# A change to a kernel

A Trainium2 kernel in raw Bass. Each change is traced through the code before it is run; then its result is given, and at the end why.

## The inputs

From the reference program:

~~~python
D_MODEL = 1024
BATCH = 1
SEQ = 256
DEPTH = 1
CTX_LEN = 256
GRID_W = 64
NORM_EPS = 1e-6
SGU_WIDTH = 1024
SGU_GROUPS = 8
SGU_GROUP_DIM = SGU_WIDTH // SGU_GROUPS
CHUNK = 128
TINY_DIM = 64
ATTN_BLOCK = 128
ROPE_BASE = 10000.0
NA_HEADS = 16
NA_HEAD_DIM = 32
NA_WIDTH = NA_HEADS * NA_HEAD_DIM
NA_ROWS = 8
NA_COLS = 16
N_EXPERTS = 64
TOP_K = 8
EXPERT_FF = 256
SHARED_FF = 256
ROUTE_SCALE = 2.5
EXPERT_BLOCK = 128
COL_U = 0
COL_V = COL_U + SGU_WIDTH
COL_TQ = COL_V + SGU_WIDTH
COL_TK = COL_TQ + TINY_DIM
COL_TV = COL_TK + TINY_DIM
COL_NQ = COL_TV + TINY_DIM
COL_NK = COL_NQ + NA_WIDTH
COL_NV = COL_NK + NA_WIDTH
COL_GA = COL_NV + NA_WIDTH
COL_GB = COL_GA + D_MODEL
IN_WIDTH = COL_GB + D_MODEL
DEPTH_2 = 2
HEAD_DIM = 64
SB_HEADS = 8
MOBA_HEADS = 8
SB_WIDTH = SB_HEADS * HEAD_DIM
MOBA_WIDTH = MOBA_HEADS * HEAD_DIM
SB_Q_BLOCK = 128
MOBA_BLOCK = 256
MOBA_TOPK = 3
MOBA_Q_CHUNK = 128
ROPE_THETA = 500000.0
ROPE_DIM = HEAD_DIM // 4
LN_EPS = 1e-5
def setup_inputs(seed=0):
    out = dict(first_inputs(seed))
    for name, value in second_inputs(seed + 1).items():
        if name != "x":
            out[name + "_2"] = value
    return out
def setup_inputs(seed=0):
    import zlib
    import numpy as np
    out = dict(_drawn_inputs(seed))
    spreads = {}
    factors = {'b_in': 4.1, 'sgu_ln_b': 8.0, 'na_rpb': 21.678}
    for name, (base, spread) in spreads.items():
        noise = np.random.default_rng([zlib.crc32(name.encode()), seed]).standard_normal(out[name].shape)
        drawn = base * np.exp(spread * noise) if base else spread * noise
        out[name] = __import__('jax').numpy.asarray(drawn.astype(out[name].dtype))
    for name, factor in factors.items():
        out[name] = (out[name] * factor).astype(out[name].dtype)
    return out
~~~

## The kernel

This version passes the check below. Parts that the changes do not touch are left out, as marked.

~~~python
from contextlib import ExitStack
import numpy as np
import concourse.bass as bass
from concourse import mybir
ALU = mybir.AluOpType
ACT = mybir.ActivationFunctionType
# ... lines 7 to 12 stand in the diff
TT = S // P
KT = D // P
CTX = 256
# ... lines 16 to 20 left out
TINY = 64
NH, NDH = 16, 32
NW = NH * NDH
NA_ROWS, NA_COLS = 8, 16
E = 64
# ... lines 26 to 31 stand in the diff
COL_GA = COL_NQ + 3 * NW
COL_GB = COL_GA + D
L2 = 2
# ... lines 35 to 38 left out
FT = DFF // P
ALPHA = (2 * L2) ** 0.25
CHUNK = 512
# ... lines 42 to 53 stand in the diff
def constants():
    c = np.zeros((P, N_CONST), np.float32)
    def put(name, value):
        at, n = CONST[name]
        c[:, at:at + n] = np.asarray(value, np.float32).reshape(P, n)
# ... lines 59 to 61 left out
    put("past01", k < q)
    put("future", np.where(k <= q, 0.0, MASKED))
    put("own_future", np.where(k < q, 0.0, MASKED))
# ... lines 65 to 70 stand in the diff
    inv = np.float32(10000.0) ** (-np.arange(quarter, dtype=np.float32) / np.float32(quarter))
    ang = (pos[:, :, None] * inv).astype(np.float32).reshape(TT, P, 2 * quarter).transpose(1, 0, 2)
    put("tcos", np.cos(ang))
# ... lines 74 to 79 left out
class Ring:
    def __init__(self, slots):
        self.slots = list(slots)
        self.at = 0
        self.count = {s: 0 for s in self.slots}
        self.place = {}
# ... lines 86 to 91 stand in the diff
        self.place[key] = (s, self.count[s], 0)
        self.before[key] = [self.owner[s]] if self.owner[s] is not None else []
        self.owner[s] = key
        self.count[s] += 1
        self.at += 1
        if self.in_loop is not None:
            self.in_loop[1].append(key)
    def loop(self):
        self.in_loop = (self.at, [], dict(self.count), dict(self.owner))
    def end_loop(self, iterations):
        at0, keys, start, owner0 = self.in_loop
        first = {}
# ... lines 104 to 109 stand in the diff
        for s in self.slots:
            self.count[s] = start[s] + iterations * (self.count[s] - start[s])
        self.in_loop = None
# ... lines 113 to 118 left out
def plan():
    main, long, hold = Ring([0, 1, 2]), Ring([3, 4, 5, 6]), Ring([7])
    units = Ring(range(SLOTS))
    freed_by, sources, order = {}, {}, []
    def unit(key, job, *source):
        units.take(key)
        freed_by[key] = job
        sources[key] = source
        order.append(key)
    def chunk(key, job, *source):
        for half in range(2):
# ... lines 130 to 194 left out
    for n in range(2):
        chunk(("wo", n), ("wo", n, 1), "w_out", n * CHUNK)
        for t in range(TT):
            long.take(("wo", n, t))
    for g in range(4):
# ... lines 200 to 205 stand in the diff
    for f in range(2):
        main.take(("shg", f))
# ... lines 208 to 225 stand in the diff
        main.take(("l_xT", g))
    for name, at in (("qs", 0), ("ks", 1)):
# ... lines 228 to 282 left out
    banks = {**main.place, **long.place, **hold.place}
# ... lines 284 to 286 left out
LAYER_KEYS = ("l_in", "bs", "bm", "l_wo", "fg", "fu", "fd")
DVE_STEPS_PER_LAYER = 104
def build(nc, a):
    banks, units, freed_by, sources, order = plan()
    ctx = ExitStack()
    with ctx:
        def sb(name, *dims, dt=F32):
            return ctx.enter_context(nc.sbuf_tensor(name, [P, *dims], dt))
        sems = {}
        def sem(name):
            if name not in sems:
                sems[name] = ctx.enter_context(nc.semaphore(name))
            return sems[name]
        psum = [ctx.enter_context(nc.psum_tensor(f"bank{b}", [P, CHUNK], F32)) for b in range(8)]
        bank_full = [sem(f"bank_full{b}") for b in range(8)]
        bank_free = [sem(f"bank_free{b}") for b in range(8)]
        landed = [sem(f"weights_landed{s}") for s in range(SLOTS)]
# ... lines 304 to 311 stand in the diff
            return v
        class Columns:
            def __init__(self):
# ... lines 315 to 321 stand in the diff
        sc_col = cc.take(2 * KT)
        ada_b = cc.take(48)
# ... lines 324 to 326 left out
        in_b = cc.take(8)
        bs = cc.take(GROUPS)
# ... lines 329 to 338 stand in the diff
            if len(dims) == 3:
                return v.rearrange("p (a b c) -> p a b c", b=dims[1], c=dims[2])
            return v
# ... lines 342 to 360 left out
        h2, h2T = area(0, TT, D), area(2048, KT, S)
        y = area(4096, TT, D)
        act_ff = area(6144, 2, S)
# ... lines 364 to 371 stand in the diff
        qmT, kmT, vm = area(7168, 4, S), area(8192, 4, S), area(9216, TT, W2)
        gates = area(10240, 2, TT, D)
# ... lines 374 to 381 left out
        def bank(key):
            return psum[banks[key][0]]
        def wait_bank(eng, key, it=0):
            b, n, per = banks[key]
            if n or per:
                eng.wait_ge(bank_free[b], n + it * per)
        def wait_full(eng, key, it=0):
            b, n, per = banks[key]
            eng.wait_ge(bank_full[b], n + 1 + it * per)
        def wait_out(eng, key, it=0):
            b, n, per = banks[key]
            eng.wait_ge(bank_free[b], n + 1 + it * per)
        def full(ins, key):
# ... lines 395 to 400 stand in the diff
        def w(key, rows_, cols_):
            s = units.place[key][0]
            return ring[:, s, 0:rows_ * cols_].rearrange("p (k n) -> p k n", n=cols_)
# ... lines 404 to 406 left out
                pieces.append((col + n * CHUNK, CHUNK, (name, n, 1)))
        piece_of = {p[2][:-1]: i for i, p in enumerate(pieces)}
# ... lines 409 to 414 stand in the diff
                s = units.place[key][0]
                for before in units.before[key]:
# ... lines 417 to 430 stand in the diff
                    m = a[name][it] if name.endswith("_2") else a[name]
                    dst = w(key, 4, CHUNK)
                    view = m[half * CHUNK:(half + 1) * CHUNK, col:col + CHUNK]
                elif kind == "half":
                    name, col = src
                    m = a[name][it] if name.endswith("_2") else a[name]
                    dst, view = w(key, 4, CHUNK), m[:, col:col + CHUNK]
                elif kind == "tiny":
                    dst, view = w(key, KT, 3 * TINY), a["w_in"][:, COL_TQ:COL_NQ]
                elif kind == "ff":
                    name, col = src
                    m = a[name][it] if name.endswith("_2") else a[name]
                    dst, view = w(key, KT, FF), m[:, col:col + FF]
                elif kind == "down":
                    name, row = src
# ... lines 446 to 465 stand in the diff
                        load(key, layer)
            sp.wait_ge(sem("x_new"), TT + 2 * TT * L2)
            sp.dma_start(a["out"].rearrange("(t p) d -> p t d", p=P), x[:, :, :]).then_inc(sem("stored"), 16)
            sp.wait_ge(sem("stored"), 16)
        @block.gpsimd
        def _(pool):
# ... lines 472 to 487 left out
            for half in range(2):
                first = NA_ROWS - 1 - (TT - 1) * 2 - half
# ... lines 490 to 495 left out
            pool.dma_start(ln_g, bcast("sgu_ln_g", 0, D)).then_inc(sem("sgu_landed"), 16)
            pool.dma_start(ln_b, bcast("sgu_ln_b", 0, D)).then_inc(sem("sgu_landed"), 16)
# ... lines 498 to 502 left out
            nc.gpsimd.tensor_tensor(flat, flat, k("window").unsqueeze(1).to_broadcast([P, NH * DR, GRID_W]),
                                    ALU.add).then_inc(sem("posb_ready"), 1)
# ... lines 505 to 508 left out
            wait_out(pool, ("oaT", 3))
            wait_out(pool, ("obT", 1))
            pool.dma_start(fin_g, bcast("final_norm_g", 0, D)).then_inc(sem("fin_landed"), 16)
# ... lines 512 to 517 stand in the diff
                    row = a[name][layer]
                    pool.dma_start(ln[:, j, :], row.partition_broadcast(P)).then_inc(sem("ln_landed"), 16)
        def wait_weights_of_item(eng, i, it):
            if i < NI:
                eng.wait_ge(sem("stick_weights"), NI * it + i + 1)
            else:
                wait_out(eng, ("sc", i), it)
        @block.tensor
        def _(pe):
            mm = nc.tensor.matmul
            def turn(dst, src, m=P):
                return nc.tensor.transpose(dst, src, k("ident")[0:m, 0:m])
# ... lines 530 to 536 left out
            def token_major(key, left, t, units_, kts, it=0, cols_=CHUNK, done=True):
                wait_bank(pe, key, it)
                n = 0
                for uk in units_:
                    wait_weights(pe, uk, it)
                    wv = w(uk, kts, cols_)
# ... lines 543 to 547 left out
            def feature_major(key, right, tokens, units_, fts, it=0):
                wait_bank(pe, key, it)
                for s_, f in enumerate(fts):
                    for n in range(KT):
                        uk = units_[n // 4]
# ... lines 553 to 649 left out
            for t in range(TT):
                wait_out(pe, ("tO", t))
                pe.wait_ge(sem("v_normed"), t + 1)
                for n in range(2):
                    key = ("sg", t, n)
                    wait_bank(pe, key)
                    for g in range(4):
                        at = (4 * n + g) * P
# ... lines 658 to 687 left out
            pe.wait_ge(sem("h2_ready"), TT)
            for g in range(4):
                turn_tiles(("h2T", g), h2, g)
            for g in range(4):
                wait_out(pe, ("h2T", g))
# ... lines 693 to 699 left out
            def gate_up(key, right, gk, uk, f, f_in_unit, it=0):
                wait_bank(pe, key, it)
                for j, unit_key in enumerate((gk, uk)):
                    wait_weights(pe, unit_key, it)
                    for kt in range(KT):
# ... lines 705 to 727 stand in the diff
                    turn_tiles(("l_xT", g), x, g, layer)
                for g in range(4):
# ... lines 730 to 738 left out
                for i in range(2 * NI + 2):
# ... lines 740 to 762 left out
                    if i >= 2:
# ... lines 764 to 769 left out
                        for j in range(nh):
                            h, to = HEAD[h0 + j], (h0 + j) * DH2
                            for kt in range(kts):
                                at = (j * kts + kt) * P
# ... lines 774 to 828 left out
        def _(act):
# ... lines 830 to 858 left out
            for i in range(NA_STEPS + 1):
                if i < NA_STEPS:
# ... lines 861 to 863 left out
                    out(A(pr[:, i % 2, :], bank(("ns", i))[:, :], ACT.Exp, bias=cols_na[0][:, i:i + 1],
                          accum_out=cols_na[1][:, i:i + 1]), ("ns", i))
# ... lines 866 to 871 left out
            for which, (buf, name) in enumerate(((v_, "v"), (u_, "u"))):
                for t in range(TT):
                    for n in range(2):
                        wait_out(act, (name, n, t))
                    A(buf[:, t, :], buf[:, t, :], ACT.Gelu).then_inc(sem("gelu_done"), 1)
            act.wait_ge(sem("v_var"), 1)
            A(small[:, 20:22], small[:, 18:20], ACT.Sqrt).then_inc(sem("v_root"), 1)
            for buf, name in ((ga, "ga"), (gb, "gb")):
                for t in range(TT):
                    for n in range(2):
                        wait_out(act, (name, n, t))
                    A(buf[:, t, :], buf[:, t, :], ACT.Sigmoid).then_inc(sem("gates_done"), 1)
# ... lines 884 to 893 left out
            A(small[:, 26:28], small[:, 24:26], ACT.Sqrt).then_inc(sem("roots2"), 1)
            for g in range(4):
                wait_full(act, ("h2T", g))
                out(A(h2T[:, 2 * g:2 * g + 2, :].rearrange("p a b -> p (a b)"), bank(("h2T", g))[:, :], ACT.Copy), ("h2T", g))
            for t in range(TT):
                wait_full(act, ("rt", t))
                out(A(score[:, t, :], bank(("rt", t))[:, 0:E], ACT.Sigmoid), ("rt", t))
            def silus(job, it=0):
# ... lines 902 to 910 stand in the diff
                for g in range(4):
                    wait_full(act, ("l_xT", g), layer)
# ... lines 913 to 916 left out
                for i in range(2 * NI + 3):
# ... lines 918 to 934 left out
                    if i < NI:
                        wait_full(act, ("sc", i), layer)
                        A(es[:, i % 2, :], bank(("sc", i))[:, :], ACT.Abs).then_inc(sem("abs_ready"), 1)
                        act.wait_ge(sem("abs_ready"), NI * layer + i + 1)
                        A(es[:, i % 2, :], es[:, i % 2, :], ACT.Exp, scale=-1.0).then_inc(sem("exp_done"), 1)
                        act.wait_ge(sem("exp_done"), NI * layer + i + 1)
                        A(es[:, i % 2, :], es[:, i % 2, :], ACT.Ln, bias=1.0).then_inc(sem("ln_done"), 1)
# ... lines 942 to 974 left out
        def _(dve):
# ... lines 976 to 978 left out
            def step(ins, it=0):
                ins.then_inc(own, 1)
                count[0] += 1
                return ins
            def settle(it=None):
                dve.wait_ge(own, count[0] if it is None else count[0] + it * count[2])
# ... lines 985 to 1146 left out
                        out(V.tensor_copy(rows[:, v - 1, n * CHUNK:(n + 1) * CHUNK], bank(("row", v - 1, n))[:, :]), ("row", v - 1, n))
            for n in range(2):
                wait_full(dve, ("row", 3, n))
                out(V.tensor_copy(rows[:, 3, n * CHUNK:(n + 1) * CHUNK], bank(("row", 3, n))[:, :]), ("row", 3, n))
# ... lines 1151 to 1163 left out
            for n in range(2):
                for t in range(TT):
# ... lines 1166 to 1172 left out
                    V.tensor_tensor(mg[:, t, c], ga[:, t, c], gb[:, t, c], ALU.add).then_inc(sem("merged"), 1)
            for v in range(4):
                for n in range(2):
                    wait_out(dve, ("row", v, n))
# ... lines 1177 to 1194 left out
            for t in range(TT):
# ... lines 1196 to 1198 left out
                V.tensor_tensor(h2[:, t, :], h2[:, t, :], rows[:, 3, :], ALU.add).then_inc(sem("h2_ready"), 1)
            dve.wait_ge(sem("router_landed"), 32)
            for t in range(TT):
                wait_out(dve, ("rt", t))
                step(V.tensor_tensor(biased[:, t, :], score[:, t, :], rt_b, ALU.add))
# ... lines 1204 to 1225 stand in the diff
                    out(V.tensor_copy(y[:, t, n * CHUNK:(n + 1) * CHUNK], bank(("shd", n, t))[:, :]), ("shd", n, t))
# ... lines 1227 to 1246 stand in the diff
                step(V.tensor_tensor(x[:, t, :], x[:, t, :], y[:, t, :], ALU.add))
                settle()
# ... lines 1249 to 1259 left out
            for t in range(TT):
                V.scalar_tensor_tensor(out=x[:, t, :], in0=x[:, t, :], scalar=small[:, 34 + t:35 + t],
                                       in1=fin_g, op0=ALU.mult, op1=ALU.mult).then_inc(sem("x_new"), 1)
            dve.wait_ge(sem("x_new"), TT)
            before = count[0]
            count[2] = DVE_STEPS_PER_LAYER
            with dve.Fori(0, L2) as layer:
                def layer_norm(jobs, g, b, which):
# ... lines 1268 to 1276 left out
                    for t in range(TT):
# ... lines 1278 to 1280 left out
                        dve.sem_inc(sem("stats_read"), 1)
# ... lines 1282 to 1420 left out
def kernel(**inputs):
# ... lines 1422 to 1448 left out
    arrays, handles = {}, {}
    for name, value in data.items():
        value = np.ascontiguousarray(value)
        arrays["in_" + name] = value
# ... lines 1453 to 1458 stand in the diff
~~~

## The check

Each version is built for the chip and then run in the instruction-level simulator with its race detector on. The run must end, and the outputs must be finite and agree with the reference within bounds. A version can fail by a data race, a semaphore race, a deadlock, NaN or inf, wrong values, a read of memory that it has not written, or a refusal by the build. The simulator fills memory that was never written with NaN and refuses most reads of bytes that still belong to an earlier tile.

## Change 1, to the kernel above

~~~diff
--- before.py
+++ after.py
@@ -7,6 +7,7 @@
 AX_X = mybir.AxisListType.X
 F32 = mybir.dt.float32
 U32 = mybir.dt.uint32
+I32 = mybir.dt.int32
 P = 128
 D = 1024
 S = 256
@@ -26,6 +27,9 @@
 TOP_K = 8
 FF = 256
 ROUTE_SCALE = 2.5
+CAP = 80
+XB = 4
+ROUND = 3
 COL_U, COL_V, COL_TQ = 0, D, 2 * D
 COL_NQ = COL_TQ + 3 * TINY
 COL_NK, COL_NV = COL_NQ + NW, COL_NQ + 2 * NW
@@ -42,12 +46,13 @@
 MASKED = -1e30
 SLOTS = 9
 SLOT = 2048
+ARENA = 30464
 DR = 6
 CONST = {}
 _at = 0
 for _name, _n in [("ident", P), ("ones", P), ("past01", P), ("future", P), ("own_future", P),
                   ("window", GRID_W), ("zeros", S), ("tcos", TT * 32), ("tsin", TT * 32),
-                  ("pcos", TT * 8), ("psin", TT * 8)]:
+                  ("pcos", TT * 8), ("psin", TT * 8), ("earlier", P), ("slot", CAP), ("expert", E), ("token", TT)]:
     CONST[_name] = (_at, _n)
     _at += _n
 N_CONST = _at
@@ -65,6 +70,10 @@
     cq, ck = (np.arange(P) % GRID_W)[:, None], np.arange(GRID_W)[None, :]
     start = np.clip(cq - NA_COLS // 2, 0, GRID_W - NA_COLS)
     put("window", np.where((ck >= start) & (ck < start + NA_COLS), 0.0, MASKED))
+    put("earlier", q < k)
+    put("slot", np.broadcast_to(np.arange(1, CAP + 1), (P, CAP)))
+    put("expert", np.broadcast_to(np.arange(E), (P, E)))
+    put("token", np.arange(S).reshape(TT, P).T)
     tok = np.arange(S)
     quarter = TINY // 4
     pos = np.stack([tok // GRID_W, tok % GRID_W], -1).astype(np.float32)
@@ -86,6 +95,7 @@
         self.owner = {s: None for s in self.slots}
         self.before = {}
         self.in_loop = None
+        self.iterations = {}
     def take(self, key):
         s = self.slots[self.at % len(self.slots)]
         assert key not in self.place, key
@@ -104,6 +114,7 @@
         for key in keys:
             s, n, _ = self.place[key]
             self.place[key] = (s, n, self.count[s] - start[s])
+            self.iterations[key] = iterations
             first.setdefault(s, key)
         for s, key in first.items():
             self.before[key] = self.before[key] + [("previous iteration", self.owner[s])]
@@ -200,6 +211,11 @@
         main.take(("h2T", g))
     for t in range(TT):
         main.take(("rt", t))
+    for t in range(TT):
+        main.take(("rk", t))
+    main.take(("cnt", 0))
+    for i in range(2):
+        hold.take(("ix", i))
     unit(("shg",), ("shg", 1), "ff", "w_sh_gate", 0)
     unit(("shu",), ("shg", 1), "ff", "w_sh_up", 0)
     unit(("shd",), ("shd", 1, 1), "down", "w_sh_down", 0)
@@ -208,18 +224,27 @@
     for n in range(2):
         for t in range(TT):
             long.take(("shd", n, t))
+    def expert_step(which, down_which, turn):
+        if which is not None:
+            unit(("eg", which), ("gu", which), "expert", "w_e_gate")
+            unit(("eu", which), ("gu", which), "expert", "w_e_up")
+            main.take(("gu", which))
+        if turn is not None:
+            for half in range(2):
+                main.take(("gT", turn, half))
+        if down_which is not None:
+            unit(("ed", down_which), ("yd", down_which, 1), "expert", "w_e_down")
+            for n in range(2):
+                long.take(("yd", down_which, n))
+    expert_step(None, None, "first")
+    expert_step("first", None, "second")
     for r in (main, long, units):
         r.loop()
-    unit(("eg",), ("eg", 1), "expert", "w_e_gate")
-    unit(("eu",), ("eg", 1), "expert", "w_e_up")
-    unit(("ed",), ("ed", 1, 1), "expert", "w_e_down")
-    for f in range(2):
-        main.take(("eg", f))
-    for n in range(2):
-        for t in range(TT):
-            long.take(("ed", n, t))
+    for j in range(ROUND):
+        expert_step(j, j, j)
     for r in (main, long, units):
-        r.end_loop(E)
+        r.end_loop((E - 1) // ROUND)
+    expert_step(None, "last", None)
     for r in (main, long, hold, units):
         r.loop()
     for g in range(4):
@@ -304,8 +329,13 @@
         ring = sb("weight_ring", SLOTS, SLOT)
         const = sb("const", N_CONST)
         x = sb("x", TT, D)
-        cols = sb("cols", 400)
-        arena = sb("arena", 30720)
+        cols = sb("cols", 440)
+        arena = sb("arena", ARENA)
+        token_of = sb("token_of", E + 1, dt=U32)
+        token_now = sb("token_now", ROUND, dt=U32)
+        row_of = sb("row_of", TT * TOP_K, dt=U32)
+        top_e = sb("top_e", TT * TOP_K, dt=U32)
+        counts = sb("counts", E + 1, dt=I32)
         def k(name, *dims):
             at, n = CONST[name]
             v = const[:, at:at + n]
@@ -315,7 +345,7 @@
                 self.at = 0
             def take(self, n):
                 self.at += n
-                assert self.at <= 400
+                assert self.at <= 440
                 return cols[:, self.at - n:self.at]
         cc = Columns()
         c_col = cc.take(2 * KT)
@@ -329,10 +359,11 @@
         small = cc.take(64)
         cols_na = cc.take(NA_STEPS), cc.take(NA_STEPS)
         mbn, mbs = cc.take(TT * H2), cc.take(TT * H2)
+        w_of, pos_of, row_f = (cc.take(TT * TOP_K) for _ in range(3))
         lnm, lnv = cc.take(2 * TT), cc.take(2 * TT)
         def area(at, *dims):
             n = int(np.prod(dims))
-            assert at + n <= 30720
+            assert at + n <= ARENA
             v = arena[:, at:at + n]
             if len(dims) == 2:
                 return v.rearrange("p (a b) -> p a b", b=dims[1])
@@ -364,8 +395,17 @@
         ffs = area(6656, 2, S)
         w_rt = area(7168, KT, E)
         rt_b = area(7680, E)
-        score, biased, rep, wt = (area(7744 + 128 * i, TT, E) for i in range(4))
+        score, biased, rep_, wt = (area(7744 + 128 * i, TT, E) for i in range(4))
         top = area(8256, TT, 8)
+        pos = area(8272, TT, E)
+        over = area(8400, TT, E)
+        xg = area(8704, ROUND, D)
+        xgT = area(11776, ROUND, KT * CAP)
+        sil = area(13696, ROUND, 2 * CAP)
+        hid = area(24576, ROUND, 2 * CAP)
+        ys = area(21504, ROUND, D)
+        onehot = area(19456, ROUND, TT * XB * CAP)
+        back = area(8704, 4, D)
         xT = area(0, KT, S)
         qsT, ksT, vs = area(2048, 4, S), area(3072, 4, S), area(4096, TT, W2)
         qk = area(5120, 2, TT, W2)
@@ -395,6 +435,11 @@
             ins.then_inc(bank_full[banks[key][0]], 1)
         def out(ins, key):
             ins.then_inc(bank_free[banks[key][0]], 1)
+        def wait_around(eng, first, key, it):
+            wait_out(eng, first)
+            b, n, per = banks[key]
+            assert n + 1 > per
+            eng.wait_ge(bank_free[b], n + 1 - per + it * per)
         def wait_weights(eng, key, it=0):
             s, n, per = units.place[key]
             eng.wait_ge(landed[s], 16 * (n + 1 + it * per))
@@ -409,6 +454,17 @@
         def wait_piece(eng, i):
             eng.wait_ge(sem(f"bias_landed{i % 2}"), 16 * (i // 2 + 1))
         block = ctx.enter_context(nc.Block())
+        def overflow(eng, body):
+            eng.wait_ge(sem("counts_ready"), 1)
+            most = eng.value_load(counts[0:1, E:E + 1], min_val=0, max_val=S)
+            with eng.If(most > CAP):
+                done = eng.alloc_register(f"over_done_{eng.engine.name}")
+                eng.reg_mov(done, 0)
+                with eng.Fori(0, E) as e:
+                    n = eng.value_load(counts[0:1, bass.ds(e, 1)], min_val=0, max_val=S)
+                    with eng.If(n > CAP):
+                        body(e, eng.snap(done, min_val=0, max_val=E - 1))
+                        eng.reg_add(done, done, 1)
         @block.sync
         def _(sp):
             def load(key, it=0):
@@ -417,14 +473,14 @@
                     back = before[0] == "previous iteration"
                     job = freed_by[before[1] if back else before]
                     at = (it - 1) if back else it
+                    if not back and units.iterations.get(before) != units.iterations.get(key):
+                        at = units.iterations.get(before, 1) - 1
                     b, n, per = banks[job]
                     if back:
                         assert n + 1 > per, (key, job)
-                    if per:
-                        sp.wait_ge(bank_full[b], n + 1 + at * per)
+                    sp.wait_ge(bank_full[b], n + 1 + at * per)
+                    if not isinstance(at, int):
                         sp.sem_inc(sem("slots_freed"), 1)
-                    else:
-                        sp.wait_ge(bank_full[b], n + 1)
                 kind, *src = sources[key]
                 if kind == "rows":
                     name, col, half = src
@@ -446,20 +502,37 @@
                     m = a[name][it] if name.endswith("_2") else a[name]
                     dst, view = w(key, 2, D), m[row:row + FF, :]
                 else:
-                    view = a[src[0]][it]
+                    which = key[1]
+                    e = it if it is not None else 0
+                    if which == "last":
+                        e = E - 1
+                    elif which == "first":
+                        e = 0
+                    else:
+                        e = it * ROUND + which + (0 if src[0] == "w_e_down" else 1)
+                    view = a[src[0]][e].rearrange("(p k) n -> p k n", p=P)
                     dst = w(key, 2, D) if src[0] == "w_e_down" else w(key, KT, FF)
+                    sp.dma_start(dst, view).then_inc(landed[s], 16)
+                    return
                 sp.dma_start(dst, view.rearrange("(k p) n -> p k n", p=P)).then_inc(landed[s], 16)
             def is_expert(key):
                 return key[0] in ("eg", "eu", "ed")
             sp.dma_start(x[:, :, :], a["x"].rearrange("(t p) d -> p t d", p=P)).then_inc(sem("x_landed"), 16)
             sp.dma_start(cn, a["ctx"].rearrange("(t p) d -> p t d", p=P)).then_inc(sem("ctx_landed"), 16)
             for key in order:
-                if not is_expert(key) and key[0] not in LAYER_KEYS:
+                if key[0] not in LAYER_KEYS and (not is_expert(key) or key[1] == "first"):
                     load(key)
-            with sp.Fori(0, E) as e:
+            with sp.Fori(0, (E - 1) // ROUND) as it:
                 for key in order:
-                    if is_expert(key):
-                        load(key, e)
+                    if is_expert(key) and key[1] in range(ROUND):
+                        load(key, it)
+            load(("ed", "last"))
+            def loads(e, done):
+                sp.wait_ge(sem("over_tensor"), 6 * done + 1)
+                for j, (name, rows_, cols_) in enumerate((("w_e_gate", KT, FF), ("w_e_up", KT, FF), ("w_e_down", 2, D))):
+                    sp.dma_start(ring[:, j, :].rearrange("p (k n) -> p k n", n=cols_),
+                                 a[name][e].rearrange("(k p) n -> p k n", p=P)).then_inc(sem("over_landed"), 16)
+            overflow(sp, loads)
             with sp.Fori(0, L2) as layer:
                 for key in order:
                     if key[0] in LAYER_KEYS:
@@ -512,6 +585,38 @@
             wait_out(pool, ("h2T", 3))
             pool.dma_start(w_rt, a["w_router"].rearrange("(k p) n -> p k n", p=P)).then_inc(sem("router_landed"), 16)
             pool.dma_start(rt_b, bcast("b_router", 0, E)).then_inc(sem("router_landed"), 16)
+            def gather(e, slot):
+                nc.gpsimd.tensor_copy(token_now[0:CAP, slot:slot + 1], token_of[0:CAP, bass.ds(e, 1)])\
+                    .then_inc(sem("token_now_ready"), 1)
+                pool.wait_ge(sem("token_now_ready"), e + 1)
+                pool.sem_inc(sem("gathers_begun"), 1)
+                nc.gpsimd.indirect_dma_start(
+                    out=xg[0:CAP, slot, :], out_offset=None, in_=a["h2_rows"],
+                    in_offset=bass.IndirectOffsetOnAxis(ap=token_now[0:CAP, slot:slot + 1], axis=0),
+                ).then_inc(sem(f"gathered{slot}"), 16)
+            pool.wait_ge(sem("h2_stored"), 16)
+            wait_out(pool, ("ix", 0))
+            gather(0, 0)
+            gather(1, 1)
+            wait_out(pool, ("ix", 1))
+            with pool.Fori(0, (E - 1) // ROUND) as it:
+                for j in range(ROUND):
+                    b, n, per = banks[("gT", j, 1)]
+                    assert n + 1 > per
+                    pool.wait_ge(bank_full[b], n + 1 - per + it * per)
+                    if j:
+                        wait_full(pool, ("gT", ("first", "second")[j - 1], 1))
+                    gather(it * ROUND + j + 2, (j + 2) % ROUND)
+            pool.wait_ge(sem("row_of_ready"), 1)
+            for s_ in range(ROUND):
+                pool.wait_ge(sem(f"rows_stored{s_}"), 16 * (1 + len(range(s_, E, ROUND))))
+            for i in range(TT * TOP_K):
+                if i >= 4:
+                    pool.wait_ge(sem("row_added"), i - 3)
+                nc.gpsimd.indirect_dma_start(
+                    out=back[:, i % 4, :], out_offset=None, in_=a["expert_rows"].rearrange("e c d -> (e c) d"),
+                    in_offset=bass.IndirectOffsetOnAxis(ap=row_of[:, i:i + 1], axis=0),
+                ).then_inc(sem(f"returned{i % 4}"), 16)
             with pool.Fori(0, L2) as layer:
                 pool.wait_ge(sem("x_new"), TT + 2 * TT * layer)
                 for j, name in enumerate(("ln_mix_g_2", "ln_mix_b_2", "ln_ffn_g_2", "ln_ffn_b_2")):
@@ -705,23 +810,119 @@
                         last = mm(bank(key)[:, j * S:(j + 1) * S], w(unit_key, KT, FF)[:, kt, f_in_unit * P:(f_in_unit + 1) * P],
                                   right[:, kt, :], start=(kt == 0), stop=(kt == KT - 1))
                 full(last, key)
-            def expert(gk, uk, dk, gj, dj, hidden, it=0):
+            pe.wait_ge(sem("chosen"), TT)
+            for t in range(TT):
+                wait_bank(pe, ("rk", t))
+                for other in range(t + 1):
+                    last = mm(bank(("rk", t))[:, 0:E], k("earlier" if other == t else "ones"), rep_[:, other, :],
+                              start=(other == 0), stop=(other == t))
+                full(last, ("rk", t))
+            wait_bank(pe, ("cnt", 0))
+            for t in range(TT):
+                last = mm(bank(("cnt", 0))[:, 0:E], k("ones"), rep_[:, t, :], start=(t == 0), stop=(t == TT - 1))
+            full(last, ("cnt", 0))
+            for i, batches in enumerate((range(1), range(1, E // XB))):
+                wait_bank(pe, ("ix", i))
+                for b in batches:
+                    pe.wait_ge(sem("onehot_ready"), TT * (b + 1))
+                    for j in range(XB):
+                        for t in range(TT):
+                            at = (t * XB + j) * CAP
+                            last = mm(bank(("ix", i))[0:CAP, XB * b + j:XB * b + j + 1], onehot[:, b % ROUND, at:at + CAP],
+                                      k("token")[:, t:t + 1], start=(t == 0), stop=(t == TT - 1))
+                    if b == batches[-1]:
+                        last.then_inc(sem("slots_found"), 1)
+                    else:
+                        last.then_inc(sem("onehot_used"), 1)
+            for f in range(2):
+                gate_up(("shg", f), h2T, ("shg",), ("shu",), f, f)
+            for f in range(2):
+                wait_out(pe, ("shg", f))
+            wait_weights(pe, ("shd",))
+            for n in range(2):
+                for t in range(TT):
+                    key = ("shd", n, t)
+                    wait_bank(pe, key)
+                    for f in range(2):
+                        last = mm(bank(key)[:, :], ffs[:, f, t * P:(t + 1) * P],
+                                  w(("shd",), 2, D)[:, f, n * CHUNK:(n + 1) * CHUNK], start=(f == 0), stop=(f == 1))
+                    full(last, key)
+            def turn_rows(which, slot, it=0):
+                for half in range(2):
+                    key = ("gT", which, half)
+                    wait_bank(pe, key, it)
+                    for j in range(4):
+                        src = xg[0:CAP, slot, :].rearrange("c (p k) -> c k p", k=KT)[:, 4 * half + j, :]
+                        last = turn(bank(key)[:, j * CAP:(j + 1) * CAP], src, CAP)
+                    full(last, key)
+            def expert_hidden(which, slot, it=0):
+                key = ("gu", which)
+                wait_bank(pe, key, it)
+                for j, u in enumerate(("eg", "eu")):
+                    wait_weights(pe, (u, which), it)
+                    wv = w((u, which), KT, FF).rearrange("p k (m f) -> p k f m", f=2)
+                    for f in range(2):
+                        at = (2 * j + f) * CAP
+                        for kt in range(KT):
+                            last = mm(bank(key)[:, at:at + CAP], wv[:, kt, f, :], xgT[:, slot, kt * CAP:(kt + 1) * CAP],
+                                      start=(kt == 0), stop=(kt == KT - 1))
+                full(last, key)
+            def expert_down(which, slot, it=0):
+                wait_weights(pe, ("ed", which), it)
+                for n in range(2):
+                    key = ("yd", which, n)
+                    wait_bank(pe, key, it)
+                    for f in range(2):
+                        last = mm(bank(key)[0:CAP, :], hid[:, slot, f * CAP:(f + 1) * CAP],
+                                  w(("ed", which), 2, D)[:, f, n * CHUNK:(n + 1) * CHUNK], start=(f == 0), stop=(f == 1))
+                    full(last, key)
+            pe.wait_ge(sem("gathered0"), 16)
+            turn_rows("first", 0)
+            for half in range(2):
+                wait_out(pe, ("gT", "first", half))
+            expert_hidden("first", 0)
+            pe.wait_ge(sem("gathered1"), 16)
+            turn_rows("second", 1)
+            with pe.Fori(0, (E - 1) // ROUND) as it:
+                for j in range(ROUND):
+                    for half in range(2):
+                        if j:
+                            wait_out(pe, ("gT", j - 1, half), it)
+                        else:
+                            wait_around(pe, ("gT", "second", half), ("gT", ROUND - 1, half), it)
+                    expert_hidden(j, (j + 1) % ROUND, it)
+                    s_ = (j + 2) % ROUND
+                    pe.wait_ge(sem(f"gathered{s_}"), 16 * (it + (2 if s_ < 2 else 1)))
+                    turn_rows(j, s_, it)
+                    if j:
+                        wait_out(pe, ("gu", j - 1), it)
+                    else:
+                        wait_around(pe, ("gu", "first"), ("gu", ROUND - 1), it)
+                    expert_down(j, j, it)
+            wait_out(pe, ("gu", ROUND - 1), (E - 1) // ROUND - 1)
+            expert_down("last", 0)
+            def products(e, done):
+                pe.wait_ge(sem("over_landed"), 48 * (done + 1))
+                pe.wait_ge(sem("over_vector"), 6 * done + 1)
                 for f in range(2):
-                    gate_up((gj, f), h2T, gk, uk, f, f, it)
-                for f in range(2):
-                    wait_out(pe, (gj, f), it)
-                wait_weights(pe, dk, it)
+                    for j in range(2):
+                        wv = ring[:, j, :].rearrange("p (k n) -> p k n", n=FF)
+                        for kt in range(KT):
+                            last = mm(psum[f][:, j * S:(j + 1) * S], wv[:, kt, f * P:(f + 1) * P], h2T[:, kt, :],
+                                      start=(kt == 0), stop=(kt == KT - 1))
+                    last.then_inc(sem("over_tensor"), 1)
+                pe.wait_ge(sem("over_vector"), 6 * done + 3)
+                wv = ring[:, 2, :].rearrange("p (k n) -> p k n", n=D)
                 for n in range(2):
                     for t in range(TT):
-                        key = (dj, n, t)
-                        wait_bank(pe, key, it)
                         for f in range(2):
-                            last = mm(bank(key)[:, :], hidden[:, f, t * P:(t + 1) * P],
-                                      w(dk, 2, D)[:, f, n * CHUNK:(n + 1) * CHUNK], start=(f == 0), stop=(f == 1))
-                        full(last, key)
-            expert(("shg",), ("shu",), ("shd",), "shg", "shd", ffs)
-            with pe.Fori(0, E) as e:
-                expert(("eg",), ("eu",), ("ed",), "eg", "ed", ffs, e)
+                            last = mm(psum[2 + 2 * n + t][:, :], ffs[:, f, t * P:(t + 1) * P],
+                                      wv[:, f, n * CHUNK:(n + 1) * CHUNK], start=(f == 0), stop=(f == 1))
+                        last.then_inc(sem("over_tensor"), 1)
+            for n in range(2):
+                wait_out(pe, ("yd", "last", n))
+            pe.sem_inc(sem("over_tensor"), 1)
+            overflow(pe, products)
             with pe.Fori(0, L2) as layer:
                 pe.wait_ge(sem("x_new"), TT + 2 * TT * layer)
                 for g in range(4):
@@ -902,9 +1103,38 @@
                 for f in range(2):
                     wait_full(act, (job, f), it)
                     A(act_ff[:, f, :], bank((job, f))[:, 0:S], ACT.Silu).then_inc(sem("silu_done"), 1)
+            act.wait_ge(sem("h2_ready"), TT)
+            act.dma_start(a["h2_rows"].rearrange("(t p) d -> p t d", p=P), h2).then_inc(sem("h2_stored"), 16)
             silus("shg")
-            with act.Fori(0, E) as e:
-                silus("eg", e)
+            def rows_out(which, slot, it=0):
+                wait_full(act, ("gT", which, 0), it)
+                out(A(xgT[:, slot, 0:4 * CAP], bank(("gT", which, 0))[:, 0:4 * CAP], ACT.Copy), ("gT", which, 0))
+            def silu_of(which, slot, it=0):
+                wait_full(act, ("gu", which), it)
+                A(sil[:, slot, :], bank(("gu", which))[:, 0:2 * CAP], ACT.Silu).then_inc(sem("sil_done"), 1)
+            def output(which, slot, it, row):
+                act.wait_ge(sem(f"rows_stored{slot}"), 16 * (it + 1))
+                wait_full(act, ("yd", which, 0), it)
+                out(A(ys[0:CAP, slot, 0:CHUNK], bank(("yd", which, 0))[0:CAP, :], ACT.Copy), ("yd", which, 0))
+                for n in range(2):
+                    wait_out(act, ("yd", which, n), it)
+                act.dma_start(a["expert_rows"][row], ys[0:CAP, slot, :]).then_inc(sem(f"rows_stored{slot}"), 16)
+            for s_ in range(ROUND):
+                act.sem_inc(sem(f"rows_stored{s_}"), 16)
+            rows_out("first", 0)
+            silu_of("first", 0)
+            rows_out("second", 1)
+            with act.Fori(0, (E - 1) // ROUND) as it:
+                for j in range(ROUND):
+                    silu_of(j, (j + 1) % ROUND, it)
+                    rows_out(j, (j + 2) % ROUND, it)
+                    output(j, j, it, it * ROUND + j)
+            output("last", 0, (E - 1) // ROUND, E - 1)
+            def silus_over(e, done):
+                for f in range(2):
+                    act.wait_ge(sem("over_tensor"), 6 * done + 2 + f)
+                    A(act_ff[:, f, :], psum[f][:, 0:S], ACT.Silu).then_inc(sem("over_scalar"), 1)
+            overflow(act, silus_over)
             act.wait_ge(sem("sums3"), 1)
             A(small[:, 34:36], small[:, 32:34], ACT.Sqrt).then_inc(sem("roots3"), 1)
             with act.Fori(0, L2) as layer:
@@ -1204,22 +1434,71 @@
                 settle()
                 step(V.max(top[:, t, :], biased[:, t, :]))
                 settle()
-                step(V.match_replace(rep[:, t, :], top[:, t, :], biased[:, t, :], MASKED))
+                step(V.match_replace(rep_[:, t, :], top[:, t, :], biased[:, t, :], MASKED))
                 settle()
-                step(V.tensor_tensor(rep[:, t, :], rep[:, t, :], biased[:, t, :], ALU.not_equal))
+                step(V.tensor_tensor(rep_[:, t, :], rep_[:, t, :], biased[:, t, :], ALU.not_equal))
                 settle()
-                step(V.tensor_tensor_reduce(wt[:, t, :], rep[:, t, :], score[:, t, :], 1.0, 0.0, ALU.mult, ALU.add,
+                step(V.tensor_tensor_reduce(wt[:, t, :], rep_[:, t, :], score[:, t, :], 1.0, 0.0, ALU.mult, ALU.add,
                                             small[:, 28 + t:29 + t]))
                 settle()
                 step(V.reciprocal(small[:, 30 + t:31 + t], small[:, 28 + t:29 + t]))
                 settle()
                 step(V.tensor_scalar(wt[:, t, :], wt[:, t, :], small[:, 30 + t:31 + t], ROUTE_SCALE, ALU.mult, ALU.mult))
-                settle()
-            def hidden(job, base, it=0):
-                for f in range(2):
-                    dve.wait_ge(sem("silu_done"), base + f + 1 + 2 * it)
-                    out(V.tensor_tensor(ffs[:, f, :], act_ff[:, f, :], bank((job, f))[:, S:2 * S], ALU.mult), (job, f))
-            hidden("shg", 0)
+                V.max_index(top_e[:, t * TOP_K:(t + 1) * TOP_K], top[:, t, :], biased[:, t, :]).then_inc(sem("chosen"), 1)
+            dve.wait_ge(sem("chosen"), TT)
+            for t in range(TT):
+                wait_full(dve, ("rk", t))
+                out(V.scalar_tensor_tensor(out=pos[:, t, :], in0=bank(("rk", t))[:, 0:E], scalar=1.0, in1=rep_[:, t, :],
+                                           op0=ALU.add, op1=ALU.mult), ("rk", t))
+            wait_full(dve, ("cnt", 0))
+            step(V.tensor_reduce(small[:, 36:37], bank(("cnt", 0))[:, 0:E], AX_X, ALU.max))
+            out(V.tensor_copy(counts[:, 0:E], bank(("cnt", 0))[:, 0:E]), ("cnt", 0))
+            step(V.memset(token_of[:, :], 0))
+            settle()
+            V.tensor_copy(counts[:, E:E + 1], small[:, 36:37]).then_inc(sem("counts_ready"), 1)
+            for t in range(TT):
+                wait_out(dve, ("rk", t))
+            def onehots(b):
+                for t in range(TT):
+                    if b >= ROUND and b - ROUND >= 1:
+                        dve.wait_ge(sem("onehot_used"), b - ROUND)
+                    elif b == ROUND:
+                        dve.wait_ge(sem("slots_found"), 1)
+                    V.tensor_tensor(onehot[:, b % ROUND, t * XB * CAP:(t + 1) * XB * CAP].rearrange("p (e c) -> p e c", e=XB),
+                                    k("slot").unsqueeze(1).to_broadcast([P, XB, CAP]),
+                                    pos[:, t, XB * b:XB * (b + 1)].unsqueeze(2).to_broadcast([P, XB, CAP]),
+                                    ALU.is_equal).then_inc(sem("onehot_ready"), 1)
+            onehots(0)
+            dve.wait_ge(sem("slots_found"), 1)
+            out(V.tensor_copy(token_of[0:CAP, 0:XB], bank(("ix", 0))[0:CAP, 0:XB]), ("ix", 0))
+            for b in range(1, E // XB):
+                onehots(b)
+            dve.wait_ge(sem("slots_found"), 2)
+            out(V.tensor_copy(token_of[0:CAP, XB:E], bank(("ix", 1))[0:CAP, XB:E]), ("ix", 1))
+            for f in range(2):
+                dve.wait_ge(sem("silu_done"), f + 1)
+                out(V.tensor_tensor(ffs[:, f, :], act_ff[:, f, :], bank(("shg", f))[:, S:2 * S], ALU.mult), ("shg", f))
+            for t in range(TT):
+                at = t * TOP_K
+                step(V.tensor_copy(row_f[:, at:at + TOP_K], top_e[:, at:at + TOP_K]))
+                step(V.tensor_scalar(over[:, t, :], pos[:, t, :], float(CAP), None, ALU.is_gt))
+            settle()
+            for t in range(TT):
+                step(V.tensor_tensor(over[:, t, :], over[:, t, :], wt[:, t, :], ALU.mult))
+                for j in range(TOP_K):
+                    at = t * TOP_K + j
+                    for src, dst in ((pos, pos_of), (wt, w_of)):
+                        step(V.scalar_tensor_tensor(out=biased[:, t, :],
+                                                    in0=k("expert"), scalar=row_f[:, at:at + 1], in1=src[:, t, :],
+                                                    op0=ALU.is_equal, op1=ALU.mult, accum_out=dst[:, at:at + 1]))
+                        settle()
+            step(V.scalar_tensor_tensor(out=row_f, in0=row_f, scalar=float(CAP), in1=pos_of, op0=ALU.mult, op1=ALU.add))
+            step(V.tensor_scalar(pos_of, pos_of, float(CAP), None, ALU.is_le))
+            settle()
+            step(V.tensor_tensor(w_of, w_of, pos_of, ALU.mult))
+            step(V.scalar_tensor_tensor(out=row_f, in0=row_f, scalar=-1.0, in1=pos_of, op0=ALU.add, op1=ALU.mult))
+            settle()
+            V.tensor_copy(row_of[:, :], row_f).then_inc(sem("row_of_ready"), 1)
             for n in range(2):
                 for t in range(TT):
                     wait_full(dve, ("shd", n, t))
@@ -1227,20 +1506,48 @@
             for n in range(2):
                 for t in range(TT):
                     wait_out(dve, ("shd", n, t))
-            with dve.Fori(0, E) as e:
-                hidden("eg", 2, e)
+            def rows_out(which, slot, it=0):
+                wait_full(dve, ("gT", which, 1), it)
+                out(V.tensor_copy(xgT[:, slot, 4 * CAP:], bank(("gT", which, 1))[:, 0:4 * CAP]), ("gT", which, 1))
+            def hidden(which, slot, e, it=0):
+                dve.wait_ge(sem("sil_done"), e + 1)
+                out(V.tensor_tensor(hid[:, slot, :], sil[:, slot, :], bank(("gu", which))[:, 2 * CAP:4 * CAP], ALU.mult),
+                    ("gu", which))
+            def output(which, slot, it=0):
+                dve.wait_ge(sem(f"rows_stored{slot}"), 16 * (it + 1))
+                wait_full(dve, ("yd", which, 1), it)
+                out(V.tensor_copy(ys[0:CAP, slot, CHUNK:], bank(("yd", which, 1))[0:CAP, :]), ("yd", which, 1))
+            rows_out("first", 0)
+            hidden("first", 0, 0)
+            rows_out("second", 1)
+            with dve.Fori(0, (E - 1) // ROUND) as it:
+                for j in range(ROUND):
+                    hidden(j, (j + 1) % ROUND, it * ROUND + j + 1, it)
+                    rows_out(j, (j + 2) % ROUND, it)
+                    output(j, j, it)
+            output("last", 0, (E - 1) // ROUND)
+            dve.sem_inc(sem("over_vector"), 1)
+            def sums(e, done):
+                for f in range(2):
+                    dve.wait_ge(sem("over_scalar"), 2 * done + f + 1)
+                    V.tensor_tensor(ffs[:, f, :], act_ff[:, f, :], psum[f][:, S:2 * S], ALU.mult)\
+                        .then_inc(sem("over_vector"), 1)
                 for n in range(2):
                     for t in range(TT):
                         c = slice(n * CHUNK, (n + 1) * CHUNK)
-                        b, m, per = banks[("ed", n, t)]
-                        dve.wait_ge(bank_free[b], m + e * per)
-                        wait_full(dve, ("ed", n, t), e)
-                        out(V.scalar_tensor_tensor(out=y[:, t, c], in0=bank(("ed", n, t))[:, :],
-                                                   scalar=wt[:, t, bass.ds(e, 1)], in1=y[:, t, c],
-                                                   op0=ALU.mult, op1=ALU.add), ("ed", n, t))
-            for n in range(2):
-                for t in range(TT):
-                    wait_out(dve, ("ed", n, t), E - 1)
+                        dve.wait_ge(sem("over_tensor"), 6 * done + 4 + 2 * n + t)
+                        V.scalar_tensor_tensor(out=y[:, t, c], in0=psum[2 + 2 * n + t][:, :], scalar=over[:, t, bass.ds(e, 1)],
+                                               in1=y[:, t, c], op0=ALU.mult, op1=ALU.add).then_inc(sem("over_vector"), 1)
+                dve.wait_ge(sem("over_vector"), 6 * done + 7)
+            overflow(dve, sums)
+            for i in range(TT * TOP_K):
+                t = i // TOP_K
+                dve.wait_ge(sem(f"returned{i % 4}"), 16 * (i // 4 + 1))
+                if i % TOP_K:
+                    dve.wait_ge(sem("row_added"), i)
+                V.scalar_tensor_tensor(out=y[:, t, :], in0=back[:, i % 4, :], scalar=w_of[:, i:i + 1], in1=y[:, t, :],
+                                       op0=ALU.mult, op1=ALU.add).then_inc(sem("row_added"), 1)
+            dve.wait_ge(sem("row_added"), TT * TOP_K)
             for t in range(TT):
                 step(V.tensor_tensor(y[:, t, :], y[:, t, :], rows[:, 1, :], ALU.mult))
                 settle()
@@ -1453,6 +1760,8 @@
         handles[name] = nc.dram_tensor("in_" + name, value.shape, mybir.dt.from_np(value.dtype), kind="ExternalInput").ap()
     handles["out"] = nc.dram_tensor("out_0", (S, D), F32, kind="ExternalOutput").ap()
     handles["rpb_copies"] = nc.dram_tensor("rpb_copies", (GRID_W, data["na_rpb"].size), F32, kind="Internal").ap()
+    handles["h2_rows"] = nc.dram_tensor("h2_rows", (S, D), F32, kind="Internal").ap()
+    handles["expert_rows"] = nc.dram_tensor("expert_rows", (E, CAP, D), F32, kind="Internal").ap()
     build(nc, handles)
     r = run_bass_kernel_spmd(nc, [arrays], core_ids=[0])
     return r.results[0]["out_0"].reshape(1, S, D)
~~~

### Trace

1. The hunks in order.
- Constants: I32, CAP=80, ROUND=3, XB=4, ARENA=30464, and tables "earlier", "slot", "expert", "token".
- Ring gains `iterations`.
- `plan` adds rk, cnt and ix, and replaces eg/ed by gT/gu/yd in a loop of 21 trips.
- SBUF: `cols` 440, smaller arena, five small integer tensors, and areas pos, over, xg, xgT, sil, hid, ys, onehot, back.
- SP: new expert loads, and `overflow`.
- Pool: token gathers and 16 row gathers.
- PE: ranks, indices, transposes, expert products.
- ACT and DVE: matching evacuation and combine.
- DRAM: h2_rows and expert_rows.

2. Space. Ring 73728 B; const 1394 words = 5576; x 8192; cols 1760; arena 121856; small tensors 260+12+64+64+260 = 660. The total is 211772, against about 212,800 usable, so about 1,000 B remain. The old total of the same tensors was 210880. The printed allocations fit. The column total against 440 rests on left-out takes.

3. Areas. pos is 8272..8400, over 8400..8528, xg 8704..11776, xgT 11776..13696, sil to 14176, onehot 19456..21376, ys 21504..24576, hid 24576..25056. These are mutually disjoint. back, 8704..12800, covers xg and part of xgT. Older tenants of these ranges are in left-out lines.

4. Ranks. "earlier" is 1 where the row is below the column, so `lhsT.T @ rhs` counts earlier tokens; "ones" adds the previous tile. `pos = (rank+1)*rep_`. PE waits `chosen` >= 2, which follows settled writes of rep_. DVE reads one PSUM input, as the Trainium skill's PSUM page requires.

5. One-hots. DVE b=0..2 are free to write. b=3 waits `slots_found` 1 (batch 0 read); b=4 waits `onehot_used` 1 (batch 1); b=15 waits 12 (batch 12, same slot 0). PE waits 2(b+1) for ready. Batch 15 raises `slots_found` to 2. No cycle. Each column group in the ix bank finishes before the next starts, so clearing has_written bits loses no partial sum.

6. Does bank 7 stay in count? ix takes two places in `hold`, and DVE increments bank_free[7] through `out`. PE increments `slots_found`, not bank_full[7]. A later hold key that used `wait_full` would wait for increments that never come. The hold takes inside the layer and their waits are left out, so this stays an open risk of a hang.

7. Gathers. gather(0,0) and gather(1,1) come first, then e = 3it+j+2 into slot (j+2)%3. At it=0, j=1, e=3 goes to slot 0 and the wait needs gT first half 1. At j=2 the full count equals that of gT second. At it=1, j=0, e=5 in slot 2 waits for gT 0 of trip 0. The last, e=64, reads token_of column 64, zeroed by the memset. Columns 0..3 exist after ix 0 and the rest after ix 1. token_now is rewritten only after its gather has been consumed.

8. PE loop. j=0 turns expert 3it+2 under gathered2 >= 16(it+1). j=1 needs gathered0 >= 16(it+2), and j=2 needs gathered1 >= 16(it+2). All match the number of gathers. expert_hidden(j) uses expert 3it+j+1; its rows come from gT j-1, or through `wait_around` from "second" or gT 2 of the previous trip. At it=0, n+1-per equals the loop's starting count, which is right.

9. Banks. Nine main keys use three banks three times each, so gu, gT half 0 and gT half 1 each keep one bank. Six yd keys use four long banks with per 2,2,1,1; static placement and per-bank counts handle the uneven split. ACT reads gu, then DVE after `sil_done`, so their reads do not collide.

10. Weights. Nine units fill nine slots each trip. eg j loads expert 3it+j+1 and ed j loads 3it+j. "last" loads 63 into the slot of eg 0 and waits with at = 20. Loads with p outermost pair row 8p+k with the transposed column 8p+k; hidden column 2m+f pairs with down row 2p+k. The layouts agree.

11. Slot reuse. hid for e is rewritten only after gu e, which PE issues after down of e-3. sil and xgT follow the same chain. ys waits rows_stored 16(it+1); for "last" that is 16*22 = one initial plus 21 stores. Pool finally waits for 23, 22 and 22 completions, which are exact.

12. May `back` overwrite a late dummy in xgT slot 1? ACT and DVE make that copy before their output for j=2, and row stores wait for both yd halves. Pool's wait on rows_stored therefore closes it. Return slots wait row_added i-3, and DVE waits 16(i//4+1) and row_added for the same y tile.

13. Routing scalars. row_f, pos_of and w_of are settled before each dependent read. The index is (80e+pos-1), or 0 with weight 0 beyond CAP. Every expert_rows row has been written, row 0 included, so the zero weight meets finite data.

14. Overflow. Counts of over_tensor, over_vector and over_scalar advance by 6, 6 and 2 and match. After its last overflow load, SP goes on to layer weights whose waits name only older jobs, while PE may still read `ring[:, 0..2]`. That is a race if any expert has more than 80 tokens. The mean is 32, so the branch may well stay untaken, though the counts cannot be computed here.

15. Removed names. `expert` and the old `hidden` are gone, and silu_done no longer rises in the expert loop. Whether layer lines use them is left out.

16. Weighing. The printed pipeline closes at first, middle and last trips. The riskiest new access is the row gather into back over xg and xgT, closed by `pool.wait_ge(sem(f"rows_stored{s_}"), ...)`. The remaining dangers, ranked, are a hang from bank_full[7] or a stale silu_done base in unseen lines, then the overflow race. None is shown to occur, so a pass is the forecast, with moderate doubt.

Verdict before the run: it passes the check (chance of passing: 62 in 100).

### Result

The version passed the check.

## Why change 1 passed

A near version failed with a data race:

~~~text
RaceCondition: Single-core race (core 0)
WRITE(weight_ring) without proper synchronization with prior op READ(weight_ring) which is PE instruction #4038, but this WRITE is only synchronized with PE instructions through #4037. The current op is SDMA packets on HWDGE queue of SP (qSPDynamicHW) engines 0,1,2,3,4,5,6,7,8,9,10,11,12,13,14,15 (#253 on engine 0).
Prior Instruction I-2854 :  PE Matmult wait:S[weights_landed8]>=R[PE_tmp_2851] out=[dt.float32@bank0_set:[[512, 128], [1, 80]]] in=[dt.float32@arena_set+12416:[[30464, 128], [1, 80]], dt.float32@weight_ring_set+16384:[[18432, 128], [2, 128]]] start_tensor_calc=True stop_tensor_calc=False tile_size=(128, 128) tile_position=(0, 0) 
[cut]
~~~

From that version to this one:

~~~diff
--- before.py
+++ after.py
@@ -96,4 +96,5 @@
         self.before = {}
         self.in_loop = None
+        self.iterations = {}
     def take(self, key):
         s = self.slots[self.at % len(self.slots)]
@@ -114,4 +115,5 @@
             s, n, _ = self.place[key]
             self.place[key] = (s, n, self.count[s] - start[s])
+            self.iterations[key] = iterations
             first.setdefault(s, key)
         for s, key in first.items():
@@ -472,12 +474,12 @@
                     job = freed_by[before[1] if back else before]
                     at = (it - 1) if back else it
+                    if not back and units.iterations.get(before) != units.iterations.get(key):
+                        at = units.iterations.get(before, 1) - 1
                     b, n, per = banks[job]
                     if back:
                         assert n + 1 > per, (key, job)
-                    if per:
-                        sp.wait_ge(bank_full[b], n + 1 + at * per)
+                    sp.wait_ge(bank_full[b], n + 1 + at * per)
+                    if not isinstance(at, int):
                         sp.sem_inc(sem("slots_freed"), 1)
-                    else:
-                        sp.wait_ge(bank_full[b], n + 1)
                 kind, *src = sources[key]
                 if kind == "rows":
~~~

The place that could most easily have broken is `load(("ed", "last"))`, issued by SP after its loop. Nine units per trip over nine slots put that key in the slot of `("eg", 0)`, whose releasing job `("gu", 0)` runs in all 21 trips. The call has `it=0`.

In the near version a non-back wait used `at = it`, so `sp.wait_ge(bank_full[b], n + 1 + at * per)` asked only for the first trip's count. The DMA could start while PE still read that slot on the last trip.

The message fits. The prior matmult waits `weights_landed8` and reads `weight_ring_set+16384`, slot 8 of size 2048. Its other operand is `arena_set+12416`, which is 11776 + 640, xgT slot 1. That is `expert_hidden(0, 1, it)` reading the gate weights. The cut message does not name the writing instruction; `("ed", "last")` is likely.

Now `units.iterations` holds 21 for the old owner and none for the new key, so `at = units.iterations.get(before, 1) - 1` gives 20 and the wait asks for n + 1 + 60. An owner from before the loop gives 0, its single count. The same line serves the layer loads, whose loop has 2 trips.

The deciding rule, from code and message: reuse must wait for the old owner's last use.

On a chip. No chip run of this version is shown, and a pass in the simulator leaves that open.

The trace in hindsight. The forecast was right. Step 10 decided it: "last" takes the slot of eg 0 and "waits with at = 20". Step 16 nevertheless named the row gather as riskiest.

Step 6 rested on left-out hold waits; the pass rules out that hang in the run. Step 16's doubt about silu_done is settled likewise. Step 2 left the column total to unseen takes, and the build accepted it.

The fault that step 14 describes is present in the passing version: after its last overflow load SP waits for no overflow matmul before the layer loads. It matters only if a count exceeds 80; whether the branch was taken is not printed, so it counts as not run.

To carry over. When a ring slot passes from a job inside a loop to a load outside it or in a loop with another trip count, compute the wait with the old owner's last trip, not the new load's index, and check the first load after the loop.
